# A change to a kernel

A Trainium2 kernel in raw Bass. Each change is traced through the code before it is run; then its result is given, and at the end why.

## The inputs

From the reference program:

~~~python
D_MODEL = 1024
BATCH = 1
SEQ = 512
DEPTH = 1
N_ATT_HEADS = 8
HEAD_DIM = 64
ATT_WIDTH = N_ATT_HEADS * HEAD_DIM
Q_BLOCK = 128
CONV_WIDTH = 512
CONV_K = 3
N_GROUPS = 4
EXPERTS_PER_GROUP = 4
N_EXPERTS = N_GROUPS * EXPERTS_PER_GROUP
TOP_K_IN_GROUP = 2
D_EXPERT = 256
PLE_DIM = 256
EPS = 1e-6
NEG_INF = -1e30
PROJ_SIZES = (ATT_WIDTH, ATT_WIDTH, ATT_WIDTH, N_ATT_HEADS,
              CONV_WIDTH, CONV_WIDTH, CONV_WIDTH, D_MODEL, D_MODEL)
PROJ_WIDTH = 3 * ATT_WIDTH + N_ATT_HEADS + 3 * CONV_WIDTH + 2 * D_MODEL
GRID_W = 64
CTX_LEN = 256
RET_HEADS = 8
RET_QK_DIM = 64
RET_V_DIM = 128
RET_QK_WIDTH = RET_HEADS * RET_QK_DIM
RET_V_WIDTH = RET_HEADS * RET_V_DIM
CHUNK = 128
ROPE_BASE = 10000.0
FOURIER_GROUPS = 4
FOURIER_GROUP_DIM = 128
FOURIER_WIDTH = FOURIER_GROUPS * FOURIER_GROUP_DIM
Q_OFF = 0
K_OFF = Q_OFF + RET_QK_WIDTH
V_OFF = K_OFF + RET_QK_WIDTH
G_OFF = V_OFF + RET_V_WIDTH
F_OFF = G_OFF + RET_V_WIDTH
IN_COLS = F_OFF + FOURIER_WIDTH
def setup_inputs(seed=0):
    out = dict(first_inputs(seed))
    for name, value in second_inputs(seed + 1).items():
        if name != "x":
            out[name + "_2"] = value
    return out
def setup_inputs(seed=0):
    import zlib
    import numpy as np
    out = dict(_drawn_inputs(seed))
    spreads = {}
    factors = {'q_norm_g': 4.123,
     'k_norm_g': 5.447,
     'b_rg': 6.3,
     'b_re': 7.76,
     'ple_norm_g': 6.836,
     'b_mod_2': 6.312,
     'norm1_w_2': 6.115,
     'b_branch_gate_2': 39.984,
     'norm2_w_2': 4.328,
     'conv_b_2': 8.0}
    for name, (base, spread) in spreads.items():
        noise = np.random.default_rng([zlib.crc32(name.encode()), seed]).standard_normal(out[name].shape)
        drawn = base * np.exp(spread * noise) if base else spread * noise
        out[name] = __import__('jax').numpy.asarray(drawn.astype(out[name].dtype))
    for name, factor in factors.items():
        out[name] = (out[name] * factor).astype(out[name].dtype)
    return out
~~~

## The kernel

This version passes the check below. Parts that the changes do not touch are left out, as marked.

~~~python
from contextlib import ExitStack
import numpy as np
import concourse.bass as bass
from concourse import mybir
F32 = mybir.dt.float32
F32R = mybir.dt.float32r
ALU = mybir.AluOpType
ACT = mybir.ActivationFunctionType
AX = mybir.AxisListType
P = 128
T = 512
D = 1024
KC = D // P
# ... lines 14 to 42 left out
G_MOE = G_PLE + 1
G_PG = G_MOE + 48
G_RET = G_PG + 4
G_FOUR = G_RET + 16
# ... lines 47 to 50 left out
G_FFN = G_WOUT + 4
G_END = G_FFN + sum(FFN_ROUNDS) + 4 * len(FFN_ROUNDS)
R_START, R_WO, R_MOE, R_PG, R_WOUT, R_FFN = 0, 1, 2, 6, 7, 8
N_ATT, N_MOE, N_PLE, N_RET, N_FFN, N_OUT = range(6)
ROUND_OF = (R_START, R_WO, R_MOE + 3, R_PG, R_WOUT, R_FFN + 2)
# ... lines 56 to 60 left out
def shape_constants():
    ident = np.eye(P, dtype=np.float32)
    blocks = np.kron(np.eye(2, dtype=np.float32), np.ones((64, 64), np.float32))
# ... lines 64 to 88 left out
def build(nc, a, const, out):
# ... lines 90 to 93 left out
    with root:
        def buffers(stack):
            def sb(name, shape, dt=F32):
                return stack.enter_context(nc.sbuf_tensor(name, shape, dt))
# ... lines 98 to 100 left out
        sb = buffers(root)
# ... lines 102 to 104 left out
        h_hi = sb("h_hi", [P, KC, T], F32R)
        h_lo = sb("h_lo", [P, KC, T], F32R)
        small = sb("small", [P, 3, P])
        ident, head_blocks, turn = small[:, 0, :], small[:, 1, :], small[:, 2, :]
        ones = sb("ones", [P, P])
        vec = sb("vec", [P, V_COLS])
        mod = sb("mod", [P, 48, 2])
        silu_c = sb("silu_c", [P, KC, 2])
        gain = sb("gain", [P, 3, KC])
        sq = sb("sq", [P, 2, T])
        ss = sb("ss", [P, T])
        rstd = sb("rstd", [P, T])
# ... lines 117 to 122 stand in the diff
            reach_c = sb("reach_c", [P, 2, REACH_C])
            back = sb("back", [P, REACH])
        with ExitStack() as s:
            fd = buffers(s)("fd", [P, 4, NT, 2 * P])
        x = buffers(root)("x", [P, KC, T])
        first = ExitStack()
        sb = buffers(first)
        d_hi = sb("d_hi", [P, KC, T], F32R)
        d_lo = sb("d_lo", [P, KC, T], F32R)
# ... lines 132 to 175 left out
        sb = buffers(first)
        comb_all = sb("comb_all", [P, PER_GROUP, T])
        wm_raw = sb("wm_raw", [P, KC, 2 * P])
# ... lines 179 to 185 stand in the diff
        r4 = sb("r4", [P, 8, NT, 4])
        comb = sb("comb", [P, NT, EXPERTS])
        comb_row = sb("comb_row", [EXPERTS, T])
# ... lines 189 to 194 left out
        ctx_in = buffers(first)("ctx_in", [P, 2, D])
        first.close()
# ... lines 197 to 238 left out
        psum = root.enter_context(nc.psum_tensor("psum", [P, 8, T], F32))
        G = semaphores(
            "raw_in0", "raw_in1",
            "hi_ready", "lo_ready",
            "chunk_done",
# ... lines 244 to 247 left out
            "pre_ready", "h_hi_ready", "h_lo_ready",
        )
        raw_in = (G["raw_in0"], G["raw_in1"])
        def load_slot(sp, g, j, pieces):
            if not isinstance(g, int) or g >= 2:
                sp.wait_ge(G["lo_ready"], g - 1)
# ... lines 254 to 258 left out
        def split_hi(act, g, j, tiles=16):
            act.wait_ge(raw_in[j], 16 * (g - j) + 32)
            if not isinstance(g, int) or g >= 2:
                act.wait_ge(G["chunk_done"], 2 * g - 2)
            act.activation(w_hi[j][:, 0:tiles, :], raw[j][:, 0:tiles, :], ACT.Copy).then_inc(G["hi_ready"], 1)
        def split_lo(dve, g, j, tiles=16):
            dve.wait_ge(G["hi_ready"], g + 1)
            dve.tensor_tensor(w_lo[j][:, 0:tiles, :], raw[j][:, 0:tiles, :],
                              w_hi[j][:, 0:tiles, :].bitcast(F32), ALU.subtract).then_inc(G["lo_ready"], 1)
# ... lines 268 to 274 left out
        def of_halves(half, k):
            return 8 * half + k
        def of_pairs(half, k):
            return 2 * k + half
        def product(pe, to, j, tile, hi, lo, k, last, n=T):
            hi_k, lo_k = hi[:, k, 0:n], lo[:, k, 0:n]
            pe.matmul(to, w_hi[j][:, tile, :], hi_k, start=(k == 0), stop=False)
            pe.matmul(to, w_hi[j][:, tile, :], lo_k, start=False, stop=False)
            return pe.matmul(to, w_lo[j][:, tile, :], hi_k, start=False, stop=last)
        def half_slot(pe, j, half, tile_of, bank, chunks=KC):
            for k in range(chunks):
                done = product(pe, psum[:, bank, :], j, tile_of(half, k), h_hi, h_lo, k, k == chunks - 1)
            done.then_inc(G["chunk_done"], 1)
        def whole_slot(pe, g, j, tile_of, hi, lo, chunks=KC, ready=None, count=0):
            pe.wait_ge(G["lo_ready"], g + 1)
            for k in range(chunks):
                if ready is not None:
                    pe.wait_ge(ready, count + k + 1)
                for half in range(2):
                    done = product(pe, psum[:, 2 * j + half, :], j, tile_of(half, k), hi, lo, k,
                                   k == chunks - 1)
                    if k == chunks - 1:
                        done.then_inc(G["chunk_done"], 1)
        def square(act, r, c):
            act.wait_ge(G["x_ready"], 8 * r + c + 1)
            if not isinstance(r, int) or 8 * r + c >= 2:
                act.wait_ge(G["ss_added"], 8 * r + c - 1)
            act.activation(sq[:, c % 2, :], x[:, c, :], ACT.Square).then_inc(G["sq_ready"], 1)
        def add_square(dve, r, c, norms=None):
            dve.wait_ge(G["sq_ready"], 8 * r + c + 1)
            if c == 0:
                if norms:
                    dve.wait_ge(G["ms_ready"], norms)
                dve.tensor_copy(ss[:, :], sq[:, 0, :]).then_inc(G["ss_added"], 1)
            else:
                dve.wait_ge(G["ss_added"], 8 * r + c)
                dve.tensor_tensor(ss[:, :], ss[:, :], sq[:, c % 2, :], ALU.add).then_inc(G["ss_added"], 1)
        def norm_mean(pe, n):
            pe.wait_ge(G["ss_added"], 8 * ROUND_OF[n] + 8)
            if n == 0:
# ... lines 315 to 320 stand in the diff
            act.wait_ge(G["ln_ready"], n + 1)
            act.activation(rstd[:, :], rstd[:, :], ACT.Exp, scale=-0.5).then_inc(G["rstd_ready"], 1)
        def norm_hi(act, n, shift=None, between=None):
            for c in range(KC):
                act.wait_ge(G["pre_ready"], 8 * n + c + 1)
                if shift is None:
                    ins = act.activation(h_hi[:, c, :], pre[:, c % 2, :], ACT.Copy)
                else:
                    ins = act.activation(h_hi[:, c, :], pre[:, c % 2, :], ACT.Identity, bias=shift(c))
# ... lines 330 to 332 left out
        def norm_pre(dve, n, c, g):
            if c >= 2:
                dve.wait_ge(G["h_lo_ready"], 8 * n + c - 1)
            dve.scalar_tensor_tensor(out=pre[:, c % 2, :], in0=x[:, c, :], scalar=g(c), in1=rstd[:, :],
                                     op0=ALU.mult, op1=ALU.mult).then_inc(G["pre_ready"], 1)
        def norm_lo(dve, n, c, shift=None):
            dve.wait_ge(G["h_hi_ready"], 8 * n + c + 1)
            hi = h_hi[:, c, :].bitcast(F32)
            if shift is None:
                ins = dve.tensor_tensor(h_lo[:, c, :], pre[:, c % 2, :], hi, ALU.subtract)
            else:
                ins = dve.scalar_tensor_tensor(out=h_lo[:, c, :], in0=pre[:, c % 2, :], scalar=shift(c),
                                               in1=hi, op0=ALU.add, op1=ALU.subtract)
            ins.then_inc(G["h_lo_ready"], 1)
# ... lines 347 to 353 left out
        S = semaphores("x_in", "v_in", "small_in", "x_turned", "v_copied", "set_up")
# ... lines 355 to 368 left out
        def start_scalar(act):
# ... lines 370 to 385 left out
            assert 16 * (n + 5) == V_DMAS
            split_hi(act, G_FORGET, 0, 8)
            for c in range(KC):
                square(act, R_START, c)
# ... lines 390 to 405 left out
        def start_vector(dve):
            dve.memset(eps[:, :], EPS).then_inc(H["t_y"], 1)
            dve.memset(u_zero, 0.0).then_inc(M["m_y_lo"], 1)
            dve.memset(ones[:, :], 1.0).then_inc(S["set_up"], 1)
# ... lines 410 to 429 left out
        def forget_tensor(pe):
            pe.wait_ge(G["lo_ready"], 1)
            for k in range(KC):
                pe.wait_ge(G["h_lo_ready"], 8 * N_ATT + k + 1)
                done = product(pe, psum[:, 1, :], 0, k, h_hi, h_lo, k, k == KC - 1)
            done.then_inc(G["chunk_done"], 2)
# ... lines 436 to 442 left out
        def forget_scalar(act):
            act.wait_ge(G["chunk_done"], 2)
            act.wait_ge(G["h_lo_ready"], 8 * N_ATT + 8)
# ... lines 446 to 451 left out
            act.activation(f_abs, f_abs, ACT.Ln, bias=1.0).then_inc(FG["f_bias"], 1)
        def forget_vector(dve):
            dve.wait_ge(G["h_lo_ready"], 8)
# ... lines 455 to 521 left out
        def mix_tensor(pe):
# ... lines 523 to 539 left out
            def pair(m, rest):
                g, j = G_MIX + 4 * m, G_MIX % 2
                rest[0]()
                pe.wait_ge(G["lo_ready"], g + 1)
# ... lines 544 to 559 left out
                pe.wait_ge(G["lo_ready"], g + 2)
# ... lines 561 to 569 left out
                pe.wait_ge(G["lo_ready"], g + 3)
# ... lines 571 to 577 left out
                pe.wait_ge(G["lo_ready"], g + 4)
# ... lines 579 to 590 left out
        def mix_scalar(act):
            def exps(m, u):
                n = (u + 1) * P
                act.wait_ge(M["m_max"], 4 * m + u + 1)
                for h in range(2):
                    done = act.activation(prob[:, h, 0:n], prob[:, h, 0:n], ACT.Exp, bias=neg_max[:, u, h:h + 1],
                                          accum_out=row_sum[:, u, h:h + 1])
                done.then_inc(M["m_prob"], 1)
            def copy_prob(m, u):
                n = (u + 1) * P
                act.wait_ge(M["m_prob_t"], 4 * m + u + 1)
                if not (isinstance(m, int) and m == 0 and u == 0):
                    act.wait_ge(M["m_y"], 4 * m + u)
                act.activation(prob_t[:, :, 0:n], psum[:, PT0:PT0 + 2, 0:n], ACT.Copy).then_inc(M["m_prob_copied"], 1)
            def y_hi(m, u):
                act.wait_ge(M["m_y_turned"], 4 * m + u + 1)
                act.activation(d_hi[:, bass.ds(m, 1), u * P:(u + 1) * P], psum[:, YT:YT + 1, 0:P], ACT.Copy)\
                   .then_inc(M["m_y_hi"], 1)
            def sig_ga(m, i):
                act.wait_ge(G["chunk_done"], 2 * (G_MIX + 4 * m + 3) + i + 1)
                act.activation(ga[:, bass.ds(2 * m + i, 1), :], psum[:, i:i + 1, :], ACT.Sigmoid).then_inc(M["m_ga"], 1)
            def r_qk(m, i, bank):
                r = (rstd, ss)[i]
                act.wait_ge(M["m_mean"], 2 * m + i + 1)
                act.activation(r[:, :], psum[:, bank, :], ACT.Ln, bias=eps[:, 0:1], scale=1.0 / HEAD_DIM)\
# ... lines 616 to 618 left out
            def after(p):
                def t0():
                    y_hi(p, 0)
                    copy_prob(p, 2)
                    exps(p, 3)
# ... lines 624 to 631 left out
            def pair(m, rest):
# ... lines 633 to 637 left out
                act.wait_ge(G["chunk_done"], 2 * g + 1)
# ... lines 639 to 642 left out
                act.wait_ge(G["chunk_done"], 2 * g + 2)
# ... lines 644 to 650 left out
                act.wait_ge(G["chunk_done"], 2 * g + 3)
# ... lines 652 to 656 left out
                act.wait_ge(G["chunk_done"], 2 * g + 4)
                act.wait_ge(M["m_v_turned"], m + 1)
                act.activation(v_raw[:, :], psum[:, 1, :], ACT.Copy).then_inc(M["m_cc_raw"], 1)
                split_hi(act, g + 3, 1 - j)
# ... lines 661 to 670 stand in the diff
            pair(0, (nothing,) * 4)
            with act.Fori(1, 4) as m:
                pair(m, after(m - 1))
# ... lines 674 to 676 left out
        def mix_vector(dve):
            forget_vector(dve)
            def soften(m, u):
                n = (u + 1) * P
                dve.wait_ge(M["m_scores"], 4 * m + u + 1)
                dve.wait_ge(M["m_bias"], 8 * m + 2 * u + 2)
                if not (isinstance(m, int) and m == 0 and u == 0):
                    dve.wait_ge(M["m_prob_t"], 4 * m + u)
                dve.scalar_tensor_tensor(out=prob[:, :, 0:n], in0=psum[:, S0:S0 + 2, 0:n], scalar=HEAD_DIM ** -0.5,
                                         in1=bias_qk[:, :, 0:n], op0=ALU.mult, op1=ALU.add).then_inc(M["m_logits"], 1)
                dve.wait_ge(M["m_logits"], 4 * m + u + 1)
                dve.tensor_reduce(neg_max[:, u, :], prob[:, :, 0:n], AX.X, ALU.max, negate=True).then_inc(M["m_max"], 1)
# ... lines 689 to 691 left out
            def y_norm(m, u):
                dve.wait_ge(M["m_y"], 4 * m + u + 1)
                dve.wait_ge(M["m_inv"], 4 * m + u + 1)
                if not (isinstance(m, int) and m == 0 and u == 0):
# ... lines 696 to 700 left out
            def y_lo(m, u):
                dve.wait_ge(M["m_y_hi"], 4 * m + u + 1)
                block = d_hi[:, bass.ds(m, 1), u * P:(u + 1) * P].bitcast(F32)
                dve.tensor_tensor(d_lo[:, bass.ds(m, 1), u * P:(u + 1) * P], psum[:, YT:YT + 1, 0:P], block,
                                  ALU.subtract).then_inc(M["m_y_lo"], 1)
            def after(p):
                def t0():
                    y_lo(p, 0)
                    y_norm(p, 1)
                    soften(p, 3)
# ... lines 711 to 726 left out
            def pair(m, rest):
                g, j = G_MIX + 4 * m, G_MIX % 2
                split_lo(dve, g + 1, 1 - j)
                rest[0]()
                rest[1]()
                split_lo(dve, g + 2, j)
# ... lines 733 to 738 left out
                split_lo(dve, g + 3, 1 - j)
                normed(m, 1)
                dve.wait_ge(G["chunk_done"], 2 * g + 5)
# ... lines 742 to 759 stand in the diff
                                  d_hi[:, bass.ds(4 + m, 1), :].bitcast(F32), ALU.subtract).then_inc(M["m_yc_lo"], 1)
                y_norm(m, 0)
                soften(m, 2)
# ... lines 763 to 770 left out
        def mix_gpsimd(pool):
            pool.wait_ge(FG["c_col"], 1)
            pool.wait_ge(FG["c_all"], 32)
            def pair(m):
                for u in range(NT):
                    n = (u + 1) * P
                    if not (isinstance(m, int) and m == 0 and u == 0):
# ... lines 778 to 794 left out
        def merge_tensor(pe):
            j = G_MERGE % 2
            def step(m, later):
                g = G_MERGE + 2 * m
                pe.wait_ge(G["lo_ready"], g + 1)
# ... lines 800 to 803 left out
                for half in range(2):
                    half_slot(pe, j, half, of_pairs, half)
# ... lines 806 to 810 left out
                pe.wait_ge(G["lo_ready"], g + 2)
                for half in range(2):
                    for part in range(2):
                        for k in range(4):
                            t, c = of_pairs(half, 4 * part + k), 4 * part + k
                            to = psum[:, 2 + 2 * part + half, :]
                            pe.matmul(to, w_hi[1 - j][:, t, :], d_hi[:, c, :], start=(k == 0), stop=False)
                            pe.matmul(to, w_hi[1 - j][:, t, :], d_lo[:, c, :], start=False, stop=False)
                            done = pe.matmul(to, w_lo[1 - j][:, t, :], d_hi[:, c, :], start=False, stop=(k == 3))
                    done.then_inc(G["chunk_done"], 1)
# ... lines 821 to 823 left out
        def merge_scalar(act):
            j = G_MERGE % 2
            def step(m, later):
                g = G_MERGE + 2 * m
                split_hi(act, g + 1, 1 - j)
                for i in range(2):
                    act.wait_ge(G["chunk_done"], 2 * g + i + 1)
# ... lines 831 to 841 left out
        def merge_vector(dve):
            j = G_MERGE % 2
            with dve.Fori(0, 4) as m:
                g = G_MERGE + 2 * m
                split_lo(dve, g + 1, 1 - j)
                split_lo(dve, g + 2, j)
                for i in range(2):
                    dve.wait_ge(G["chunk_done"], 2 * g + i + 3)
# ... lines 850 to 859 left out
        def add_tensor(pe, g0, j0, r, hi, lo, chunks, ready, count, free):
            for s in range(4):
                if s >= 2:
# ... lines 863 to 870 stand in the diff
                    split_hi(act, g0 + s + 1, (j0 + s + 1) % 2, tiles[s])
                if s in between:
                    between[s]()
                for i in range(2):
                    square(act, r, 2 * s + i)
        def add_vector(dve, g0, j0, r, norms, by=None, tiles=(16,) * 4, between={}):
            for s in range(4):
                if tiles[s]:
                    split_lo(dve, g0 + s + 1, (j0 + s + 1) % 2, tiles[s])
                if s in between:
                    between[s]()
# ... lines 882 to 887 stand in the diff
                    else:
# ... lines 889 to 895 stand in the diff
                       "ctx_pre", "ctx_hi", "ctx_lo", "gains")
        def wo_sync(sp):
# ... lines 898 to 936 left out
        def embed_tensor(pe):
            for c in range(KC):
                if c == 0:
                    pe.wait_ge(L["p_lo"], 1)
                    pe.wait_ge(G["lo_ready"], G_PLE + 1)
                if c == 3:
                    norm_mean(pe, N_MOE)
# ... lines 944 to 946 left out
                for k in range(2):
                    done = product(pe, psum[:, EMBED_BANKS[c], :], G_PLE % 2, 8 * k + c, p_hi, p_lo, k, k == 1)
                done.then_inc(G["chunk_done"], 1) if c in (3, 7) else done.then_inc(L["p_bank"], 1)
        def copy_embedded(act, c):
            act.wait_ge(*((G["chunk_done"], 2 * G_PLE + 1 + c // 4) if c in (3, 7) else (L["p_bank"], c + 1 - c // 4)))
# ... lines 952 to 956 left out
        def embed_vector(dve):
            split_lo(dve, G_MOE, G_MOE % 2)
            norm_dve(dve, N_MOE, lambda c: vec[:, V_FFN_G + c:V_FFN_G + c + 1])
        E = semaphores("e_wr", "e_wr_hi", "e_wr_lo", "e_iota", "e_logits", "e_rows", "e_turned", "e_chain", "e_shift",
                       "e_exp", "e_comb", "e_comb_in", "e_silu", "e_up", "e_hid", "e_hi", "e_lo", "m2_in", "m2_sum",
                       "m2_ctx", "m2_used", "e_silu_c")
        w_gate = a["w_gate"].rearrange("e d f -> (e d) f")
        w_up = a["w_up"].rearrange("e d f -> (e d) f")
        w_down = a["w_down"].rearrange("e f d -> (e f) d")
        CTX_BLOCKS = 8
        def block_at(q, s):
# ... lines 968 to 973 stand in the diff
            for src, c0, n in (("w_rg", 0, GROUPS), ("w_re", GROUPS, EXPERTS)):
                with nc.allow_non_contiguous_dma(reason="a few columns of weights"):
# ... lines 976 to 980 left out
        def moe_sync(sp):
            j0 = G_MOE % 2
            def group(q):
                g = G_MOE + 12 * q
                for s in range(12):
                    if s < 8:
                        rows = bass.ds(q * 4096 + (s // 2) * D, D)
                        cols = slice((s % 2) * P, (s % 2) * P + P)
                        load_slot(sp, g + s, (j0 + s) % 2,
                                  [(8 * i, 8, P, w[rows, cols].rearrange("(k p) n -> p k n", p=P))
                                   for i, w in enumerate((w_gate, w_up))])
                    else:
                        load_slot(sp, g + s, (j0 + s) % 2,
                                  pairs(w_down[bass.ds(q * D, D), :], (s - 8) * 2 * P))
                    if s == (2 if isinstance(q, int) else 0):
                        if isinstance(q, int):
# ... lines 997 to 1005 left out
                    if n is not None:
                        if isinstance(n, int) and n == 0:
                            sp.wait_ge(G["chunk_done"], 2 * G_PLE + 2)
                        else:
                            sp.wait_ge(E["m2_sum"], 8 * n)
                        sp.dma_start(wm_raw[:, :, :], a["w_mod_2"][:, bass.ds(n * 2 * P, 2 * P)]
# ... lines 1012 to 1016 left out
        def moe_tensor(pe):
            pe.wait_ge(E["e_wr_lo"], 1)
            pe.wait_ge(L["p_done"], 3)
            for k in range(KC):
                pe.wait_ge(G["h_lo_ready"], 8 * N_MOE + k + 1)
                to = psum[:, 6, :]
                pe.matmul(to, wr_hi[:, k, :], h_hi[:, k, :], start=(k == 0), stop=False)
                pe.matmul(to, wr_hi[:, k, :], h_lo[:, k, :], start=False, stop=False)
                done = pe.matmul(to, wr_lo[:, k, :], h_hi[:, k, :], start=False, stop=(k == KC - 1))
            done.then_inc(E["e_logits"], 1)
            j0 = G_MOE % 2
# ... lines 1028 to 1038 left out
            def sum_block(q, s):
                n = block_at(q, s)
                if n is None:
                    return
                pe.wait_ge(E["m2_sum"], 8 * n + 8)
# ... lines 1044 to 1050 stand in the diff
                for s in range(8):
                    if s >= 2:
                        pe.wait_ge(E["e_silu"], 8 * q + s - 1)
                        pe.wait_ge(E["e_up"], 8 * q + s - 1)
                    elif not isinstance(q, int):
                        pe.wait_ge(G["x_ready"], 8 * r - 2 + 2 * s)
                    if isinstance(q, int) and s < 2:
                        pe.wait_ge(L["p_done"], 8)
                        pe.wait_ge(G["lo_ready"], g + s + 1)
                        j = (j0 + s) % 2
                        half_slot(pe, j, 0, of_halves, 2 * j)
                        (turn_logits, turn_comb)[s]()
# ... lines 1063 to 1078 stand in the diff
        def moe_scalar(act):
            j0 = G_MOE % 2
            split_hi(act, G_MOE + 1, (j0 + 1) % 2)
# ... lines 1082 to 1084 left out
            for v in range(2):
                act.activation(silu_c[:, :, v:v + 1], vec[:, V_C + 8 * v:V_C + 8 * v + 8]
                               .rearrange("p (k o) -> p k o", o=1), ACT.Silu).then_inc(E["e_silu_c"], 1)
            split_hi(act, G_MOE + 2, j0)
            def group(q):
                g, r = G_MOE + 12 * q, R_MOE + q
                for s in range(8):
                    if s >= 2 or not isinstance(q, int):
                        split_hi(act, g + s + 1, (j0 + s + 1) % 2)
                    act.wait_ge(G["chunk_done"], 2 * (g + s) + 1)
                    act.activation(act_u[:, s % 2, :], psum[:, 2 * ((j0 + s) % 2), :], ACT.Silu)\
                       .then_inc(E["e_silu"], 1)
                    act.wait_ge(E["e_hid"], 8 * q + s + 1)
                    act.activation(d_hi[:, s, :], pre[:, s % 2, :], ACT.Copy).then_inc(E["e_hi"], 1)
                add_scalar(act, g + 8, j0, r)
# ... lines 1100 to 1102 left out
        def moe_vector(dve):
            j0 = G_MOE % 2
            dve.wait_ge(E["e_logits"], 1)
            dve.tensor_copy(rt_row[:, :], psum[0:ROUTE, 6, :]).then_inc(E["e_rows"], 1)
            split_lo(dve, G_MOE + 1, (j0 + 1) % 2)
# ... lines 1108 to 1110 left out
            split_lo(dve, G_MOE + 2, j0)
            def accumulate(q, s):
                n = block_at(q, s)
                if n is None:
                    return
# ... lines 1116 to 1127 stand in the diff
                            dve.wait_ge(count, 8 * n + k)
                            ins = dve.scalar_tensor_tensor(out=sum_v, in0=w, scalar=c, in1=sum_v, op0=ALU.mult,
                                                           op1=ALU.add)
                        ins.then_inc(count, 1)
            def group(q):
                g, r = G_MOE + 12 * q, R_MOE + q
                for s in range(8):
                    if s >= 2 or not isinstance(q, int):
                        split_lo(dve, g + s + 1, (j0 + s + 1) % 2)
# ... lines 1137 to 1139 left out
                    dve.wait_ge(G["chunk_done"], 2 * (g + s) + 2)
                    bank = 2 * ((j0 + s) % 2) + 1
# ... lines 1142 to 1148 left out
                    dve.tensor_tensor(d_lo[:, s, :], pre[:, s % 2, :], d_hi[:, s, :].bitcast(F32), ALU.subtract)\
                       .then_inc(E["e_lo"], 1)
                add_vector(dve, g + 8, j0, r, N_MOE + 1,
# ... lines 1152 to 1198 left out
        def moe_gpsimd(pool):
            pool.wait_ge(MG["g_sum"], 8)
            pool.memset(wr_raw[:, :, ROUTE:P], 0.0).then_inc(E["e_iota"], 1)
            pool.wait_ge(G["chunk_done"], 2 * (G_WO + 3) + 2)
            for i in range(4):
                pool.memset(iota4[:, i:i + 1], float(i)).then_inc(E["e_iota"], 1)
        def ple_sync(sp):
            for s in range(4):
                load_slot(sp, G_PG + s, (G_PG + s) % 2, pairs(a["w_pg"], s * 2 * P))
        def ple_tensor(pe):
# ... lines 1209 to 1217 left out
            norm_mean(pe, N_PLE)
# ... lines 1219 to 1221 left out
            for s in range(4):
                if s == 1:
                    pe.wait_ge(L["ctx_sq"], 4)
                    pe.wait_ge(L["gains"], 2)
                    for k in range(KC):
                        done = pe.matmul(psum[:, 6, 0:CTX], ones[:, :], ctx_sq[:, k, :], start=(k == 0),
                                         stop=(k == KC - 1))
                    done.then_inc(L["ctx_mean"], 1)
                if s >= 2:
# ... lines 1231 to 1238 stand in the diff
                if c % 4 < 2:
                    act.wait_ge(L["ctx_turned"], n + 1)
                    act.activation(ctx_x[:, 2 * n:2 * n + 2, :],
# ... lines 1242 to 1247 left out
            norm_rstd(act, N_PLE)
            norm_hi(act, N_PLE, between=context)
            for s in range(4):
                split_hi(act, G_PG + s + 1, (G_PG + s + 1) % 2)
                if s == 2:
                    context_scalar(act)
                for i in range(2):
                    c = 2 * s + i
                    act.wait_ge(G["chunk_done"], 2 * (G_PG + s) + i + 1)
                    if c >= 2:
# ... lines 1258 to 1264 stand in the diff
            dve.wait_ge(E["m2_used"], 24)
            bias = vec[:, V_BMOD:V_BMOD + 48]
            dve.tensor_tensor(mod[:, :, 0], psum[:, 6, 0:48], bias, ALU.add).then_inc(L["gains"], 1)
# ... lines 1268 to 1272 left out
            for s in range(4):
                split_lo(dve, G_PG + s + 1, (G_PG + s + 1) % 2)
                if s == 2:
                    dve.wait_ge(L["gains"], 5)
# ... lines 1277 to 1288 stand in the diff
            act.activation(ctx_r[:, :], psum[:, 6, 0:CTX], ACT.Ln, bias=eps[:, 0:1], scale=1.0 / D)\
               .then_inc(L["ctx_rstd"], 1)
# ... lines 1291 to 1322 left out
        def ret_sync(sp):
            def pair(m):
                for s in range(4):
                    load_slot(sp, G_RET + 4 * m + s, (G_RET + s) % 2, ret_pieces(m, s))
                    if isinstance(m, int) and s == 1:
                        sp.wait_ge(G["x_ready"], 8 * R_PG + 8)
# ... lines 1329 to 1339 left out
        def ret_scores(pe, m, n):
            pe.wait_ge(H["t_dm"], 6 * m + n) if n or not isinstance(m, int) else None
# ... lines 1342 to 1349 left out
        def ret_pv(pe, m, n):
            h = n // 3
            pe.wait_ge(H["t_dm"], 6 * m + n + 1)
            if n % 3 == 0:
                pe.wait_ge(H["t_vtok"], 2 * m + h + 1)
                if h or not isinstance(m, int):
# ... lines 1356 to 1361 left out
        def ret_mean(pe, m, h):
            pe.wait_ge(H["t_o"], 2 * m + h + 1)
            pe.matmul(psum[:, X0, :], ones[:, :], o_buf[:, :], start=True, stop=True).then_inc(H["t_mean"], 1)
        def ret_var(pe, m, h):
            pe.wait_ge(H["t_sq"], 2 * m + h + 1)
            pe.matmul(psum[:, (X1, C)[h], :], ones[:, :], o_buf[:, :], start=True, stop=True).then_inc(H["t_var"], 1)
        def ret_after_tensor(pe, p):
# ... lines 1369 to 1382 left out
                ret_mean(pe, p, 1)
            def t5():
# ... lines 1385 to 1391 stand in the diff
                        pe.wait_ge(L["ctx_lo"], k + 1)
                    product(pe, psum[:, C, 0:CTX], j, tile_of(half, k), hc_hi, hc_lo, k, k == KC - 1, CTX)
# ... lines 1394 to 1398 left out
            def pair(m, rest):
                g, j = G_RET + 4 * m, G_RET % 2
                first = rest[0] is nothing
                rest[0]()
# ... lines 1403 to 1420 stand in the diff
                context(1 - j, of_pairs, 0)
                half_slot(pe, 1 - j, 0, of_pairs, 0)
                rest[3]()
                pe.wait_ge(H["t_qraw"], m + 1)
                if not first:
# ... lines 1426 to 1429 left out
                context(1 - j, of_pairs, 1)
                half_slot(pe, 1 - j, 1, of_pairs, 1)
# ... lines 1432 to 1434 left out
                pe.wait_ge(G["lo_ready"], g + 3)
                half_slot(pe, j, 0, of_pairs, 0)
                pe.wait_ge(H["t_vraw"], 2 * m + 2)
                rest[5]()
                if not first:
# ... lines 1440 to 1442 left out
                half_slot(pe, j, 1, of_pairs, 1)
                ret_pv(pe, m, 0)
                ret_scores(pe, m, 1)
                pe.wait_ge(G["lo_ready"], g + 4)
                pe.wait_ge(H["t_silu"], 2 * m + 1)
                half_slot(pe, 1 - j, 0, of_pairs, 0)
# ... lines 1449 to 1451 left out
                half_slot(pe, 1 - j, 1, of_pairs, 1)
# ... lines 1453 to 1455 left out
        def ret_gate(act, m, i):
            act.wait_ge(G["chunk_done"], 2 * (G_RET + 4 * m + 3) + i + 1)
# ... lines 1458 to 1465 left out
        def ret_rstd(act, m, h):
            act.wait_ge(H["t_var"], 2 * m + h + 1)
            act.activation(rstd[:, :], psum[:, (X1, C)[h], :], ACT.Ln, bias=eps[:, 0:1], scale=1.0 / RET_V)\
# ... lines 1469 to 1474 left out
        def ret_scalar(act):
            norm_rstd(act, N_RET)
            norm_hi(act, N_RET, lambda c: mod[:, c, 0:1])
            act.wait_ge(H["t_const"], 64)
            act.activation(decay[:, :, :], decay[:, :, :], ACT.Exp).then_inc(H["t_dec"], 1)
            def reach_of(m, h):
                f = decay[:, 0, bass.ds(2 * m + h, 1)]
                b = decay[:, 1, bass.ds(2 * m + h, 1)]
                if h == 0 and isinstance(m, int):
                    act.wait_ge(H["t_dec"], 2)
                    act.wait_ge(H["x_out"], 16)
                if h == 0 and not isinstance(m, int):
# ... lines 1487 to 1489 left out
                if h or not isinstance(m, int):
# ... lines 1491 to 1493 left out
            def copy_v(m, h):
                g = G_RET + 4 * m + 1
                act.wait_ge(G["chunk_done"], 2 * g + h + 1)
# ... lines 1497 to 1500 left out
            def silu_g(m, i):
                act.wait_ge(G["chunk_done"], 2 * (G_RET + 4 * m + 2) + i + 1)
# ... lines 1503 to 1505 left out
            def pair(m, rest):
# ... lines 1507 to 1511 left out
                act.wait_ge(G["chunk_done"], 2 * g + 1)
# ... lines 1513 to 1515 left out
                act.wait_ge(G["chunk_done"], 2 * g + 2)
# ... lines 1517 to 1624 left out
        def four_sync(sp):
            for s in range(2):
                load_slot(sp, G_FOUR + s, (G_FOUR + s) % 2, pairs(a["w_in_2"], RF0 + s * 2 * P))
            sp.wait_ge(G["chunk_done"], 2 * G_FOUR)
# ... lines 1629 to 1642 left out
        def four_tensor(pe):
# ... lines 1644 to 1666 left out
            for t in range(12):
                s, half = G_FOUR + t // 2, t % 2
# ... lines 1669 to 1674 left out
                if half == 0:
                    pe.wait_ge(G["lo_ready"], s + 1)
# ... lines 1677 to 1690 left out
            for c in range(KC):
                s = c // 4
                if c % 4 == 0:
                    pe.wait_ge(G["lo_ready"], G_FO + s + 1)
# ... lines 1695 to 1698 left out
                done.then_inc(G["chunk_done"] if c % 2 else Z["z_bank"], 1)
        def four_scalar(act):
            rest = ret_after_scalar(act, 3)
            ret_gate(act, 3, 1)
            for t in range(12):
                if t % 2 == 0:
                    split_hi(act, G_FOUR + t // 2 + 1, (G_FOUR + t // 2 + 1) % 2)
                if 1 <= t <= 4:
                    act.wait_ge(G["chunk_done"], 2 * G_FOUR + t)
# ... lines 1708 to 1725 left out
            for c in range(KC):
# ... lines 1727 to 1729 left out
                act.activation(h_hi[:, c, :], pre[:, c % 2, :], ACT.Copy).then_inc(Z["z_mhi"], 1)
        def four_gate(act, c):
            act.wait_ge(G["chunk_done"], 2 * G_GF + c + 1)
            act.activation(gf[:, c, :], psum[:, c % 2, :], ACT.Sigmoid, bias=vec[:, V_BG + 8 + c:V_BG + 9 + c])\
               .then_inc(Z["z_gate"], 1)
        def four_vector(dve):
# ... lines 1736 to 1750 left out
            for c in range(KC):
# ... lines 1752 to 1754 left out
                dve.wait_ge(G["chunk_done"], 2 * s + c % 2 + 1)
                dve.tensor_tensor(gr[:, c, :], gr[:, c, :], psum[:, 2 * (s % 2) + c % 2, :], ALU.mult)\
                   .then_inc(Z["z_ret"], 1)
            for c in range(KC):
# ... lines 1759 to 1761 left out
                if c % 2:
                    dve.wait_ge(G["chunk_done"], 2 * s + (c % 4) // 2 + 1)
# ... lines 1764 to 1797 left out
        def ffn_tensor(pe):
            norm_mean(pe, N_FFN)
            def body(q, n):
                g, r, j0 = G_FFN + 12 * q, R_FFN + q, G_FFN % 2
# ... lines 1802 to 1811 left out
        def ffn_scalar(act):
            norm_rstd(act, N_FFN)
            norm_hi(act, N_FFN, lambda c: mod[:, 24 + c, 0:1])
            def body(q, n):
                g, r, j0 = G_FFN + 12 * q, R_FFN + q, G_FFN % 2
                for s in range(n):
                    at = 8 * q + s
                    split_hi(act, g + s + 1, (j0 + s + 1) % 2, 16 if s + 1 < n else 2 * n)
                    for half in range(2):
                        act.wait_ge(G["chunk_done"], 2 * (g + s) + half + 1)
# ... lines 1822 to 1831 left out
        def ffn_vector(dve):
            norm_dve(dve, N_FFN, lambda c: gain[:, 2, c:c + 1], lambda c: mod[:, 24 + c, 0:1])
            def body(q, n):
                g, r, j0 = G_FFN + 12 * q, R_FFN + q, G_FFN % 2
                for s in range(n):
                    at = 8 * q + s
                    split_lo(dve, g + s + 1, (j0 + s + 1) % 2, 16 if s + 1 < n else 2 * n)
                    for half in range(2):
                        col = at + half * FC
                        buf, bank = cv[:, s % 2, half, :], psum[:, 2 * ((j0 + s) % 2) + half, :]
                        dve.wait_ge(V["v_mid"], 2 * at + half + 1)
# ... lines 1843 to 1845 left out
                        dve.wait_ge(V["v_left"], 2 * at + half + 1)
# ... lines 1847 to 1937 left out
~~~

## The check

Each version is built for the chip and then run in the instruction-level simulator with its race detector on. The run must end, and the outputs must be finite and agree with the reference within bounds. A version can fail by a data race, a semaphore race, a deadlock, NaN or inf, wrong values, a read of memory that it has not written, or a refusal by the build. The simulator fills memory that was never written with NaN and refuses most reads of bytes that still belong to an earlier tile.

## Change 1, to the kernel above

~~~diff
--- before.py
+++ after.py
@@ -117,6 +117,7 @@
         pre = sb("pre", [P, 2, T])
         bias_f = sb("bias_f", [HEADS, 1])
         eps = sb("eps", [P, 1])
+        warm = sb("warm", [P, 6])
         with ExitStack() as s:
             sb = buffers(s)
             reach = sb("reach", [P, 2, REACH])
@@ -179,7 +180,7 @@
         wm_gap = sb("wm_gap", [P, 2048])
         pl = sb("pl", [P, KC, T])
         act_u = sb("act_u", [P, 2, T])
-        wm_sum = sb("wm_sum", [P, 2, 2 * P])
+        wm_sum = sb("wm_sum", [P, 2, 2, 2 * P])
         rt_row = sb("rt_row", [ROUTE, T])
         b_route = sb("b_route", [P, ROUTE])
         rt = sb("rt", [P, NT, ROUTE])
@@ -315,6 +316,7 @@
                 pe.wait_ge(S["set_up"], 1)
             pe.matmul(psum[:, 7, :], ones[:, :], ss[:, :], start=True, stop=True).then_inc(G["ms_ready"], 1)
         def norm_rstd(act, n):
+            act.activation(warm[:, n:n + 1], ones[:, 0:1], ACT.Ln)
             act.wait_ge(G["ms_ready"], n + 1)
             act.activation(rstd[:, :], psum[:, 7, :], ACT.Ln, bias=eps[:, 0:1], scale=1.0 / D)\
                .then_inc(G["ln_ready"], 1)
@@ -661,10 +663,10 @@
                 r_qk(m, 1, S1)
                 exps(m, 0)
                 copy_prob(m, 0)
+                exps(m, 1)
                 split_hi(act, g + 4, j)
                 act.wait_ge(M["m_yc"], m + 1)
                 act.activation(d_hi[:, bass.ds(4 + m, 1), :], pre[:, 0:1, :], ACT.Copy).then_inc(M["m_yc_hi"], 1)
-                exps(m, 1)
                 copy_prob(m, 1)
                 exps(m, 2)
                 sig_ga(m, 0)
@@ -742,18 +744,18 @@
                 dve.wait_ge(M["m_cc_raw"], m + 1)
                 dve.tensor_tensor(u_pad[:, 2:2 + T], v_raw[:, :], psum[:, 0, :], ALU.mult).then_inc(M["m_u"], 1)
                 soften(m, 0)
-                split_lo(dve, g + 4, j)
                 dve.wait_ge(M["m_u"], m + 1)
                 taps = conv_taps
-                dve.wait_ge(G["chunk_done"], 2 * g + 6)
                 dve.tensor_scalar(pre[:, 1, :], u_pad[:, 0:T], taps(m, 0), None, ALU.mult).then_inc(M["m_conv"], 1)
                 for i in (1, 2):
                     dve.wait_ge(M["m_conv"], 3 * m + i)
                     dve.scalar_tensor_tensor(out=pre[:, 1, :], in0=u_pad[:, i:i + T], scalar=taps(m, i),
                                              in1=pre[:, 1, :], op0=ALU.mult, op1=ALU.add).then_inc(M["m_conv"], 1)
+                soften(m, 1)
+                dve.wait_ge(G["chunk_done"], 2 * g + 6)
                 dve.wait_ge(M["m_conv"], 3 * m + 3)
                 dve.tensor_tensor(pre[:, 0, :], pre[:, 1, :], psum[:, 1, :], ALU.mult).then_inc(M["m_yc"], 1)
-                soften(m, 1)
+                split_lo(dve, g + 4, j)
                 invert(m, 0)
                 dve.wait_ge(M["m_yc_hi"], m + 1)
                 dve.tensor_tensor(d_lo[:, bass.ds(4 + m, 1), :], pre[:, 0:1, :],
@@ -863,8 +865,17 @@
                     pe.wait_ge(G["x_ready"], 8 * r + 2 * s - 2)
                 else:
                     free(s)
-                whole_slot(pe, g0 + s, (j0 + s) % 2, of_pairs, hi, lo, chunks,
-                           ready if s == 0 else None, count)
+                if s < 3:
+                    whole_slot(pe, g0 + s, (j0 + s) % 2, of_pairs, hi, lo, chunks,
+                               ready if s == 0 else None, count)
+                else:
+                    last_slot(pe, g0 + s, (j0 + s) % 2, hi, lo, chunks)
+        def last_slot(pe, g, j, hi, lo, chunks=KC):
+            pe.wait_ge(G["lo_ready"], g + 1)
+            for half in range(2):
+                for k in range(chunks):
+                    done = product(pe, psum[:, 2 * j + half, :], j, of_pairs(half, k), hi, lo, k, k == chunks - 1)
+                done.then_inc(G["chunk_done"], 1)
         def add_scalar(act, g0, j0, r, tiles=(16,) * 4, between={}):
             for s in range(4):
                 if tiles[s]:
@@ -882,6 +893,8 @@
                 for i in range(2):
                     c = 2 * s + i
                     bank = psum[:, 2 * ((j0 + s) % 2) + i, :]
+                    if c == 7:
+                        add_square(dve, r, 6, norms)
                     dve.wait_ge(G["chunk_done"], 2 * (g0 + s) + i + 1)
                     if by is None:
                         ins = dve.tensor_tensor(x[:, c, :], x[:, c, :], bank, ALU.add)
@@ -889,7 +902,7 @@
                         ins = dve.scalar_tensor_tensor(out=x[:, c, :], in0=bank, scalar=by(c), in1=x[:, c, :],
                                                        op0=ALU.mult, op1=ALU.add)
                     ins.then_inc(G["x_ready"], 1)
-                for i in range(2):
+                for i in range(s // 3, 2):
                     add_square(dve, r, 2 * s + i, norms)
         L = semaphores("p_in", "p_turned", "p_hi", "p_lo", "p_done", "pg_sig", "pg_gated",
                        "p_bank", "ctx_in", "ctx_turned", "ctx_copied", "ctx_sq", "ctx_mean", "ctx_rstd",
@@ -968,6 +981,8 @@
             if isinstance(q, int):
                 return s - 2 if 2 <= s <= 10 else None
             return 5 * q + 4 + s // 2 if s % 2 and s <= 9 else None
+        def buffer_of(n):
+            return n % 2 if isinstance(n, int) else 0
         def has_ctx(n):
             return isinstance(n, int) and n < CTX_BLOCKS
         def route_load(eng):
@@ -1044,7 +1059,7 @@
                 for v in range(2 if has_ctx(n) else 1):
                     for half in range(2):
                         done = pe.matmul(psum[:, 6, bass.ds(48 * v + 2 * n + half, 1)],
-                                         wm_sum[:, v, half * P:(half + 1) * P], ones[:, 0:1], start=True, stop=True)
+                                         wm_sum[:, buffer_of(n), v, half * P:(half + 1) * P], ones[:, 0:1], start=True, stop=True)
                 done.then_inc(E["m2_used"], 1)
             def group(q):
                 g, r = G_MOE + 12 * q, R_MOE + q
@@ -1063,16 +1078,19 @@
                         half_slot(pe, j, 1, of_halves, 2 * j + 1)
                     else:
                         whole_slot(pe, g + s, (j0 + s) % 2, of_halves, h_hi, h_lo)
-                    sum_block(q, s)
+                    sum_block(q, s - 1)
                 for s in range(4):
                     if s >= 2:
                         pe.wait_ge(G["x_ready"], 8 * r + 2 * s - 2)
                     else:
                         pe.wait_ge(E["e_silu"], 8 * q + 7 + s)
                         pe.wait_ge(E["e_up"], 8 * q + 7 + s)
-                    whole_slot(pe, g + 8 + s, (j0 + s) % 2, of_pairs, d_hi, d_lo, KC,
-                               E["e_lo"] if s == 0 else None, 8 * q)
-                    sum_block(q, 8 + s)
+                    if s < 3:
+                        whole_slot(pe, g + 8 + s, (j0 + s) % 2, of_pairs, d_hi, d_lo, KC,
+                                   E["e_lo"] if s == 0 else None, 8 * q)
+                    else:
+                        last_slot(pe, g + 8 + s, (j0 + s) % 2, d_hi, d_lo)
+                    sum_block(q, 7 + s)
             group(0)
             with pe.Fori(1, 4) as q:
                 group(q)
@@ -1116,12 +1134,12 @@
                 dve.wait_ge(E["m2_in"], 16 * n + 16)
                 if isinstance(n, int) and n == 0:
                     dve.wait_ge(E["e_silu_c"], 2)
-                else:
-                    dve.wait_ge(E["m2_used"], n)
+                elif not isinstance(n, int) or n >= 2:
+                    dve.wait_ge(E["m2_used"], n - 1 if isinstance(n, int) else n)
                 for v in ((1, 0) if has_ctx(n) else (0,)):
                     count = E[("m2_sum", "m2_ctx")[v]]
                     for k in range(KC):
-                        w, sum_v, c = wm_raw[:, k, :], wm_sum[:, v, :], silu_c[:, k, v:v + 1]
+                        w, sum_v, c = wm_raw[:, k, :], wm_sum[:, buffer_of(n), v, :], silu_c[:, k, v:v + 1]
                         if k == 0:
                             ins = dve.tensor_scalar(sum_v, w, c, None, ALU.mult)
                         else:
@@ -1231,8 +1249,11 @@
                     pe.wait_ge(L["pg_sig"], 2 * s - 2)
                 else:
                     pe.wait_ge(G["x_ready"], 8 * R_PG)
-                whole_slot(pe, G_PG + s, (G_PG + s) % 2, of_pairs, h_hi, h_lo, KC,
-                           G["h_lo_ready"] if s == 0 else None, 8 * N_PLE)
+                if s < 3:
+                    whole_slot(pe, G_PG + s, (G_PG + s) % 2, of_pairs, h_hi, h_lo, KC,
+                               G["h_lo_ready"] if s == 0 else None, 8 * N_PLE)
+                else:
+                    last_slot(pe, G_PG + s, (G_PG + s) % 2, h_hi, h_lo)
         def ple_scalar(act):
             def context(c):
                 n = 2 * (c // 4) + c % 2
@@ -1258,7 +1279,9 @@
                         act.wait_ge(G["x_ready"], 8 * R_PG + c - 1)
                     act.activation(sig[:, i, :], psum[:, 2 * ((G_PG + s) % 2) + i, :], ACT.Sigmoid)\
                        .then_inc(L["pg_sig"], 1)
-                for i in range(2):
+                    if c == 6:
+                        square(act, R_PG, 6)
+                for i in range(s // 3, 2):
                     square(act, R_PG, 2 * s + i)
         def ple_vector(dve):
             norm_dve(dve, N_PLE, lambda c: vec[:, V_PLE_G + c:V_PLE_G + c + 1])
@@ -1277,12 +1300,14 @@
                     context_vector(dve)
                 for i in range(2):
                     c = 2 * s + i
+                    if c == 7:
+                        add_square(dve, R_PG, 6, N_PLE + 1)
                     dve.wait_ge(L["pg_sig"], c + 1)
                     dve.wait_ge(L["p_done"], c + 1)
                     dve.tensor_tensor(sig[:, i, :], sig[:, i, :], pl[:, c, :], ALU.mult).then_inc(L["pg_gated"], 1)
                     dve.wait_ge(L["pg_gated"], c + 1)
                     dve.tensor_tensor(x[:, c, :], x[:, c, :], sig[:, i, :], ALU.add).then_inc(G["x_ready"], 1)
-                for i in range(2):
+                for i in range(s // 3, 2):
                     add_square(dve, R_PG, 2 * s + i, N_PLE + 1)
         def context_scalar(act):
             act.wait_ge(L["ctx_mean"], 1)
@@ -1385,7 +1410,6 @@
                 ret_var(pe, p, 1)
             return t0, t1, t2, t3, t4, t5
         def ret_tensor(pe):
-            norm_mean(pe, N_RET)
             def context(j, tile_of, half, first=False):
                 for k in range(KC):
                     if first:
@@ -1403,18 +1427,17 @@
                 pe.wait_ge(G["lo_ready"], g + 1)
                 context(j, of_halves, 0, first)
                 if first:
+                    norm_mean(pe, N_RET)
                     pe.wait_ge(G["x_ready"], 8 * R_PG + 8)
-                    for k in range(KC):
-                        pe.wait_ge(G["h_lo_ready"], 8 * N_RET + k + 1)
-                        done = product(pe, psum[:, 0, :], j, k, h_hi, h_lo, k, k == KC - 1)
-                    done.then_inc(G["chunk_done"], 1)
+                    assert j == 0
+                    whole_slot(pe, g, j, of_halves, h_hi, h_lo, KC, G["h_lo_ready"], 8 * N_RET)
                 else:
                     pe.wait_ge(H["t_gate"], 2 * m - 1)
                     half_slot(pe, j, 0, of_halves, 0)
                 rest[1]()
                 if not first:
                     pe.wait_ge(H["t_gate"], 2 * m)
-                half_slot(pe, j, 1, of_halves, 1)
+                    half_slot(pe, j, 1, of_halves, 1)
                 rest[2]()
                 pe.wait_ge(G["lo_ready"], g + 2)
                 pe.wait_ge(H["t_kraw"], m + 1)
~~~

### Trace

1. The hunks, in order.
- `warm` [P,6] is added, 24 bytes per partition.
- `wm_sum` grows to [P,2,2,256], which is 2 KiB more.
- `norm_rstd` gains a Ln of `ones[:, 0:1]` into `warm[:, n]`.
- Mix, ACT and DVE: `exps(m,1)` and `soften(m,1)` move earlier; `split_lo(g+4)` and the wait for `chunk_done` 2g+6 move later.
- `last_slot` replaces `whole_slot` at s=3 in the add, MoE and PLE phases.
- `add_square`/`square` of chunk 6 move before chunk 7.
- `buffer_of` is added, and `sum_block`/`accumulate` index `wm_sum` with it.
- PE `sum_block(q, s)` becomes `sum_block(q, s - 1)`, and `(q, 8 + s)` becomes `(q, 7 + s)`. The `m2_used` wait loosens for Python-integer n.
- Retention: `norm_mean(N_RET)` moves after the first context product, and the first slot uses `whole_slot`.

2. `warm`: does ACT read `ones` before its memset? For n=0 the Ln precedes the `ms_ready` wait that used to bring `set_up` with it. `square(act, R_START, 7)` waits for `ss_added` 6, incremented by DVE ops queued behind `dve.memset(ones...)`, one of the first lines of `start_vector`. The VectorE queue is strict FIFO, per the Trainium skill's PSUM page. The kernel also relies on a later op's increment covering an earlier op: in `exps` only the second activation increments. The n=0 call itself is among lines left out; after the squares, the read is ordered. The six n values use six columns and nothing reads them.

3. Space: 24 bytes and 2 KiB are added to a layout with overlays whose other members are left out. The total, and which bytes `rt_row` and its followers now share, cannot be formed from the printed lines.

4. Mix: can `soften(m,1)` before `m_yc` close a cycle? It needs `m_scores` 4m+2 and `m_prob_t` 4m+1, while ACT `exps(m,1)` needs its `m_max`. ACT `exps(m,0)` and `copy_prob(m,0)` already precede it. `split_lo(g+4)` raises `lo_ready` to g+5, and the printed PE waits of pair m go only to g+4. The PE order of scores u=1 against the second half of slot g+3 is in lines left out, so no cycle is shown. The moved wait for 2g+6 still precedes the read of `psum[:, 1, :]`; the conv ops read only `u_pad`, `pre` and the taps.

5. `last_slot`: half 0 runs all k, increments, then half 1 does so. `chunk_done` still rises by two. At c=7, `add_square(6)` needs `sq_ready` 8r+7; ACT `square(6)` needs `x_ready` 8r+7, given by c=6. `range(3 // 3, 2)` leaves chunk 7 only, and s<3 gives range(0,2). In PLE, ACT increments `pg_sig` 7 before `square(R_PG, 6)`, so DVE can supply the `x_ready` it awaits. Nothing circular there.

6. Retention: `whole_slot` with j=0 writes banks 0 and 1 and increments twice; the second `half_slot` moves under `not first`, so counts agree. The `G_RET` wait for `lo_ready` rests on the split issued in PLE at s=3, ahead of the ACT wait for `ms_ready`. No cycle appears.

7. `sum_block` in the Python-integer group 0: s-1 runs -1..6 and 7+s runs 7..10. `block_at` returns s-2 for 2..10, hence blocks 0..8 once each. s=-1 fails `2 <= s`, giving None. `m2_used` ends at 9. `accumulate` of n≥2 waits for n-1, so block n-2, which held the same half of `wm_sum`, has been read. Group 0 is consistent.

8. What does s=-1 give inside `with pe.Fori(1, 4) as q`? The line is `return 5 * q + 4 + s // 2 if s % 2 and s <= 9 else None`. In Python -1 % 2 is 1, and -1 <= 9 holds, so it does not return None. -1 // 2 is -1, so the block is 5q+3. PE thus gains an extra `sum_block` at s=0 of every later group: n=8, 13, 18, each already summed. Its wait for `m2_sum` 8n+8 is already met. It ends in `done.then_inc(E["m2_used"], 1)`, an increment with no block behind it.

9. Count for q=1. Start 9; extra block 8 gives 10; block 9 (at s=2) 11; block 10 (s=4) 12; block 11 (s=6) 13; block 12, `sum_block(q, 7)` after slot g+8, 14; block 13, `sum_block(q, 9)` after slot g+10, 15. Symbolic n always uses `buffer_of` = 0 and waits for `m2_used` >= n, which should mean that blocks 0..n-1 were read. With one surplus, >= 13 holds already after block 11.

10. Does another wait protect block 12's read? DVE must produce block 13 (s=9) inside `add_vector`, where `between[s]()` stands at s=1 after `split_lo` and before that s's `chunk_done` wait; the mapping itself is left out, but `block_at(q, 9)` puts it there. By then DVE has waited for slot g+8's products: `chunk_done` 2(g+8)+2. `split_lo(g+10)` waits for `hi_ready` g+11, whose ACT split waits for `chunk_done` 2g+18, again slot g+8. PE increments those counts before its `sum_block(q, 7)` matmuls, so they do not cover them. `sq_ready` comes from ACT and x only. `m2_in` follows `m2_sum`, which DVE itself raises. So DVE's `tensor_scalar(sum_v, ...)` into `wm_sum[:, 0, 0, :]` and PE's read of block 12 from the same bytes have no order.

11. Earlier possibility: the extra read of block 8 at s=0 against DVE's write of block 9 at s=1, with its wait for 9 already met. Whether a `chunk_done` wait of s=1 intervenes depends on where `accumulate` is called, in lines left out. Later groups are worse: the surplus is 2 in q=2 and 3 in q=3.

12. The final `dve.wait_ge(E["m2_used"], 24)` is also met early, but DVE has then seen slot g+11's results, which PE issues after block 23; matmuls complete in program order, so that read stays covered.

13. Weighing: the negative s slips through the symbolic branch and adds spurious `m2_used` increments. The only guard on the single `wm_sum` buffer in the loop then opens one block early. Corrupted sums, hence wrong values, could follow on some timings, but missing order exists on every schedule. The forecast is a data race on `wm_sum` between VectorE and TensorE.

Verdict before the run: it fails with a data race (chance of passing: 6 in 100).

### Result

The version failed with a data race.

~~~text
RaceCondition: Single-core race (core 0)
WRITE(wm_sum) without proper synchronization with prior op READ(wm_sum) which is PE instruction #2388, but this WRITE is only synchronized with PE instructions through #2387.
Prior Instruction I-4786 :  PE Matmult out=[dt.float32@psum_set:R[PE_tmp_4784][[4096, 128], [1, 1]]] in=[dt.float32@ones_set:[[128, 128], [1, 1]], dt.float32@wm_sum_set:[[1024, 128], [1, 128]]] start_tensor_calc=True stop_tensor_calc=True tile_size=(128, 128) tile_position=(0, 0) 
Current Instruction I-9677 : DVE TensorScalarPtr wait:S[m2_used]>=R[DVE_tmp_9669] out=[dt.float32@wm_sum_set:[[1024, 128], [1, 256]]] in=[dt.float32@wm_raw_set:[[2048, 128], [1, 256]], dt.float32@silu_c_set:[[16, 128], [1, 1]]] op0=AluOpType.mult reverse0=False op1=AluOpType.bypass reverse1=False apply_transpose=False is_tensor_scalar_addr=False is_scalar_tensor_tensor=False is_tensor_tensor_scan=False negate_second_output=False  update:S[m2_sum]++1
~~~

## Trying a fix

Steps 8 to 10 found this: `s - 1` is -1 and adds an uncounted `m2_used` increment. DVE I-9677 therefore passes its `m2_used` wait while PE's #2388 still reads `wm_sum`. The registers do not name the block. `block_at` has to return None for negative s, which also protects any other caller.

~~~diff
--- before.py
+++ after.py
@@ -981,5 +981,5 @@
             if isinstance(q, int):
                 return s - 2 if 2 <= s <= 10 else None
-            return 5 * q + 4 + s // 2 if s % 2 and s <= 9 else None
+            return 5 * q + 4 + s // 2 if s % 2 and 0 <= s <= 9 else None
         def buffer_of(n):
             return n % 2 if isinstance(n, int) else 0
~~~

Nine increments from group 0 and five per later group make 24, matching the final wait. In the loop `m2_used` >= n again means that blocks 0 to n-1 were read, and each read waits for its own block, not for the next one, so no cycle appears. The remaining risk is a hidden fault in the PLE, retention or later phases, which likely had not run, or in the left-out overlays. Their printed counts agree. Chance of passing: 84 in 100.

The patched version failed with a data race.

~~~text
PsumBankConflict: PSUM bank conflict (core 0): PE WRITE(psum) and the earlier Activation READ(psum) both use PSUM bank 2, partitions 0-31, and nothing orders them: the earlier instruction is Activation instruction #428 and engine PE is only synchronized with Activation instructions through #427. Two engines may not access one 2048-byte PSUM bank within the same 32-partition quadrant at the same time, reads included and whether or not their bytes overlap (here partitions 0-127 on Activation and 0-127 on PE): the bank is one single-ported RAM per partition and the hardware does not arbitrate. On trn2 the NEFF runs to completion and NRT reports TRAINIUM_NC_ERROR_TYPE_PSUM_COLLISION (NRT_EXEC_COMPLETED_WITH_ERR, code 1004), a colliding read can return corrupted data and a colliding Activation or DVE write is mostly dropped; measured for every pairing of a PE write, an Activation read or write and a DVE read or write in one block, clean across quadrants and across banks. Order the two with a semaphore wait, or put them on different banks. (neuron-cc's scheduler fences such pairs, in a pas
~~~

### A second try, on top of the first

The first race is gone; a fault that it hid now shows. The message is cut and names neither PE instruction nor phase, so the place is inferred. PE writes bank 2 while Activation's #428 reads it, being ordered only through #427. This fits PLE at s=3: `split_hi` would be #427, and the `ACT.Sigmoid` for c=6, which reads bank 2, #428. `split_lo` then raises `lo_ready` to `G_RET + 1`, enough for retention's first `context`, which writes `psum[:, C, 0:CTX]`; C is likely 2. Formerly `norm_mean(pe, N_RET)` stood first, and its `ss_added` wait covered both last sigmoids. The change moved it behind `context`. A wait for `pg_sig` 8 restores that order and leaves the move in place.

~~~diff
--- before.py
+++ after.py
@@ -1426,4 +1426,6 @@
                 rest[0]()
                 pe.wait_ge(G["lo_ready"], g + 1)
+                if first:
+                    pe.wait_ge(L["pg_sig"], 8)
                 context(j, of_halves, 0, first)
                 if first:
~~~

`pg_sig` reaches 8 after both sigmoids of s=3, so banks 2 and 3 are free before `context`. ACT needs slot results that PE has already issued, and `x_ready` and `ss_added` from DVE, so no cycle arises, and no count changes. The risks are the inferred place and the left-out value of C, and hidden faults in retention, Fourier or the feed-forward part, where a `last_slot` or `warm` access could still lack order. Chance of passing: 83 in 100.

The patched version passed the check.

The run bears out both patched lines together: -1 now gives None, and the new wait orders PE behind the PLE sigmoids. The value of C is not printed, but the pass points to bank 2: of the printed lines, only the first `context` call writes PSUM between the new wait and `norm_mean(pe, N_RET)`, whose own wait already covers the sigmoids. Both faults are cured, though this was not run on a chip. The wait gives up overlap of `context` with those sigmoids; `pg_sig` 7 would do for c=6, the bank 2 read. The hunks were not tested one by one.

## Why change 1 failed

The rule comes from the code: inside the loops every block uses buffer 0 of `wm_sum`, since `buffer_of` gives 0 for a symbolic n, and DVE's wait for `m2_used` >= n must mean that blocks 0 to n-1 have been read. Before the change `sum_block` got no negative s, so one increment stood for one block.

The extra read in q=1 is of block 8, and the wait for block 9 needs only the 9 that group 0 had already reached. The surplus then stays in the count. Block 8 against block 9 is the likely pair. For that pair the fault is the extra read, which no wait of DVE covers: the wait for 9 is met without the extra increment that the first try named as the reason.

The second rule is that two engines may not access one PSUM bank within the same 32-partition quadrant at the same time, so a PE write there must be ordered against another engine's read of that bank. `lo_ready` says that weights are split, not that a bank is free. A wait moved away from the head of `ret_tensor` had also protected the lines behind it.

A chip would be exposed too (not run): the Trainium skill's overview says engines run unsynchronized except through semaphores, and the extra matmul can put a half-rewritten sum into a `mod` column.

The trace in hindsight. The forecast before the first run was right. Steps 8 and 9 decided it: -1 passes the symbolic branch, and the recount 9, 10, 11, 12, 13, 14, 15 against 14 blocks holds. Step 10 rests on left-out lines for where `accumulate` is called. Step 11 left the pair of blocks 8 and 9 open; it is the likely first one. Step 6 counted increments but did not follow the waits that left with `norm_mean(N_RET)`; the second run showed a PSUM conflict, and the patched version, with a wait for the last sigmoids, passed.

To carry over. When a call's index is shifted by one, evaluate the index helper at the new out-of-range end in each branch, with the language's own modulo. Then recount the semaphore that each extra call raises against the wait that protects the shared buffer. When a call that waits is moved, list the reads and writes of other engines that its wait also covered for the lines it leaves.
